# A change to a kernel

A Trainium2 kernel in raw Bass. Each change is traced through the code before it is run; then its result is given, and at the end why.

## The inputs

From the reference program:

~~~python
D_MODEL = 1024
BATCH = 1
SEQ = 128
DEPTH = 2
DEC_BATCH = 1
DEC_SEQ = 256
PAST_LEN = 128
GRID_W = 64
N_MIXERS = 2
N_A_LAYERS = (DEPTH + 1) // 2
N_B_LAYERS = DEPTH // 2
A_HEAD_DIM = 64
A_HEADS = D_MODEL // A_HEAD_DIM
A_KV_HEADS = 4
B_HEAD_DIM = 64
B_HEADS = D_MODEL // (2 * B_HEAD_DIM)
N_EXPERTS = 16
N_GROUPS = 4
EXPERTS_PER_GROUP = N_EXPERTS // N_GROUPS
TOP_K = 2
D_EXPERT = 512
N_MOD = 6
ROPE_THETA = 10000.0
Q_BLOCK = 128
EPS = 1e-6
kernel_name = 'hybrid_diffusion_gqa_diffattn_grouped_moe_step'
_drawn_inputs = setup_inputs
def setup_inputs(seed: int = 0) -> dict:
    key = jax.random.key(seed)
    ks = jax.random.split(key, 32)
    f32 = jnp.float32
    nrm = lambda k, shape, s: jax.random.normal(k, shape, f32) * s
    D = D_MODEL
    return {
        'x_prompt': nrm(ks[0], (BATCH, SEQ, D), 1.0),
        'x_sample': nrm(ks[1], (DEC_BATCH, DEC_SEQ, D), 1.0),
        'cache_k_a': nrm(ks[2], (DEC_BATCH, N_A_LAYERS, PAST_LEN, A_KV_HEADS, A_HEAD_DIM), 1.0),
        'cache_v_a': nrm(ks[3], (DEC_BATCH, N_A_LAYERS, PAST_LEN, A_KV_HEADS, A_HEAD_DIM), 1.0),
        'cache_k_b': nrm(ks[4], (DEC_BATCH, N_B_LAYERS, PAST_LEN, B_HEADS, 2, B_HEAD_DIM), 1.0),
        'cache_v_b': nrm(ks[5], (DEC_BATCH, N_B_LAYERS, PAST_LEN, B_HEADS, 2 * B_HEAD_DIM), 1.0),
        'c': nrm(ks[6], (DEC_BATCH, D), 1.0),
        'c_ctx': nrm(ks[7], (D,), 1.0),
        'w_mod': nrm(ks[8], (DEPTH, D, N_MOD * D), 0.5 * D ** -0.5),
        'b_mod': nrm(ks[9], (DEPTH, N_MOD * D), 0.02),
        'g_attn': 1.0 + nrm(ks[10], (DEPTH, D), 0.02),
        'g_ffn': 1.0 + nrm(ks[11], (DEPTH, D), 0.02),
        'w_qkv_a': nrm(ks[12], (N_A_LAYERS, D, (A_HEADS + 2 * A_KV_HEADS) * A_HEAD_DIM), D ** -0.5),
        'w_o_a': nrm(ks[13], (N_A_LAYERS, A_HEADS * A_HEAD_DIM, D), (A_HEADS * A_HEAD_DIM) ** -0.5),
        'g_q_a': 1.0 + nrm(ks[14], (N_A_LAYERS, A_HEAD_DIM), 0.02),
        'g_k_a': 1.0 + nrm(ks[15], (N_A_LAYERS, A_HEAD_DIM), 0.02),
        'w_qkv_b': nrm(ks[16], (N_B_LAYERS, D, 3 * D), D ** -0.5),
        'w_o_b': nrm(ks[17], (N_B_LAYERS, D, D), D ** -0.5),
        'lam_q1': nrm(ks[18], (N_B_LAYERS, B_HEAD_DIM), 0.1),
        'lam_k1': nrm(ks[19], (N_B_LAYERS, B_HEAD_DIM), 0.1),
        'lam_q2': nrm(ks[20], (N_B_LAYERS, B_HEAD_DIM), 0.1),
        'lam_k2': nrm(ks[21], (N_B_LAYERS, B_HEAD_DIM), 0.1),
        'g_sub_b': 1.0 + nrm(ks[22], (N_B_LAYERS, 2 * B_HEAD_DIM), 0.02),
        'w_router': nrm(ks[23], (D, N_EXPERTS), D ** -0.5),
        'b_router': nrm(ks[24], (N_EXPERTS,), 0.01),
        'w_gate': nrm(ks[25], (DEPTH, N_EXPERTS, D, D_EXPERT), D ** -0.5),
        'w_up': nrm(ks[26], (DEPTH, N_EXPERTS, D, D_EXPERT), D ** -0.5),
        'w_down': nrm(ks[27], (DEPTH, N_EXPERTS, D_EXPERT, D), D_EXPERT ** -0.5),
        'g_final': 1.0 + nrm(ks[28], (D,), 0.02),
    }
def setup_inputs(seed=0):
    import zlib
    import numpy as np
    out = dict(_drawn_inputs(seed))
    spreads = {}
    factors = {'g_attn': 2.943,
     'g_q_a': 8.0,
     'g_k_a': 3.014,
     'lam_q2': 2.893,
     'lam_k2': 2.685,
     'g_sub_b': 25.651,
     'g_final': 7.495,
     'cache_k_a': 8.0,
     'cache_v_a': 8.0,
     'cache_k_b': 8.0,
     'cache_v_b': 8.0}
    for name, (base, spread) in spreads.items():
        noise = np.random.default_rng([zlib.crc32(name.encode()), seed]).standard_normal(out[name].shape)
        drawn = base * np.exp(spread * noise) if base else spread * noise
        out[name] = __import__('jax').numpy.asarray(drawn.astype(out[name].dtype))
    for name, factor in factors.items():
        out[name] = (out[name] * factor).astype(out[name].dtype)
    return out
~~~

## The kernel

This version passes the check below. Parts that the changes do not touch are left out, as marked.

~~~python
from contextlib import ExitStack
import numpy as np
import concourse.bass as bass
from concourse import mybir
F32 = mybir.dt.float32
I32 = mybir.dt.int32
ALU = mybir.AluOpType
ACT = mybir.ActivationFunctionType
X = mybir.AxisListType.X
P = 128
D = 1024
NT = 3
KC = D // P
E = 16
NG = 4
GRID_W = 64
CAP = 64
# ... lines 18 to 24 left out
DEEP = 3
N_MOD = 6
C_ID, C_UP, C_ONE = 0, 128, 256
C_COS, C_SIN = 384, 512
C_REVE, C_REVG, C_THR, C_IOTA = 640, 656, 660, 665
C_TOK = C_IOTA + CAP
# ... lines 31 to 43 left out
C_PICK = C_WIDE + E
C_N = C_PICK + 3
# ... lines 46 to 91 left out
def hybrid_step_kernel(nc, t_):
    with ExitStack() as ctx:
# ... lines 94 to 96 left out
        def S(name):
            if name not in sems:
                sems[name] = ctx.enter_context(nc.semaphore(name))
            return sems[name]
        FIRST = dict(mod_ps=12, cols_turned=4, mod_sb=12, mod_stored=32, ld_gate_attn=32, ld_cache=32, xn_ready=3,
                     xn_turned=6, mod_bias=32, hT_dve=3, hT_act=3, qkv_done=9, qkv_copied=9, qk_ready=3, qk_turned=10, qkT_dve=5,
# ... lines 103 to 116 stand in the diff
            if name.endswith("_more"):
                return tile_sem(name, l), n
            return S(name), n + (FIRST[name] if l == 1 else 0)
        mod_d = nc.dram_tensor("mod_scratch", [2, 2, N_MOD * D], F32, kind="Internal").ap()
# ... lines 121 to 124 left out
        gate_bc = sb("gate_bc", [P, 2, D])
        gate_ffn = sb("gate_ffn", [P, 2, D])
        cf = sb("cf", [P, C_N])
# ... lines 128 to 134 left out
        ss = sb("ss", [P, 64])
        rs = sb("rs", [P, 64])
# ... lines 137 to 139 left out
        work = sb("work", [P, 19520])
# ... lines 141 to 144 left out
        rkm = sb("rkm", [P, E * NT])
        rkq = sb("rkq", [P, E * NT])
        rkx = sb("rkx", [P, NT])
        PS = ctx.enter_context(nc.psum_tensor("PS", [P, 8, 512], F32))
# ... lines 149 to 161 left out
        ident = cf[:, C_ID:C_ID + P]
        upper = cf[:, C_UP:C_UP + P]
        ones = cf[:, C_ONE:C_ONE + P]
        W_R1, W_R2, W_R3, W_V, W_KT, W_P, W_SQ = 0, 3072, 6144, 9216, 13312, 17408, 18944
# ... lines 166 to 173 left out
        oT = r3.rearrange("p (k n) -> p k n", k=KC)
        v = work[:, W_V:W_V + 4096].rearrange("p (t n) -> p t n", t=4)
        kc = gate_bc[:, 0, :]
        kT = work[:, W_KT:W_KT + 4096].rearrange("p (k n) -> p k n", k=KC)
        pr_ = work[:, W_P:W_P + 1536].rearrange("p (i m n) -> p i m n", i=2, m=2)
        gate_flat = gate_bc[:].rearrange("p a b -> p (a b)")
        pra = r2.rearrange("p (i m n) -> p i m n", i=4, m=2)
        ptt = gate_flat[:, 0:1536].rearrange("p (i m n) -> p i m n", i=2, m=2)
        zero = gate_flat[:, 1536:2048]
        lamv = gate_bc[:, 1, 0:256].rearrange("p (a b) -> p a b", a=4)
# ... lines 184 to 189 stand in the diff
        hTr = work[:, W_V + 1024:W_V + 3072].rearrange("p (i b n) -> p i b n", i=2, b=2)
        sbc = work[:, W_KT:W_KT + 4096].rearrange("p (v m n) -> p v m n", v=2, m=2)
        W_E, W_S = 3072, 3072 + 3 * SLOT
        xTp = gate_flat[:, 0:1024].rearrange("p (k n) -> p k n", k=KC)
        sg = gate_flat[:, 1024:1536].rearrange("p (b n) -> p b n", b=2)
        hE = gate_flat[:, 1536:2048].rearrange("p (b n) -> p b n", b=2)
        xTx = work[:, W_S:W_S + 512].rearrange("p (k n) -> p k n", k=KC)
        hTt = work[:, W_S + 512:W_S + 1024].rearrange("p (b c n) -> p b c n", b=2, c=2)
        ys = work[:, W_S + 1024:W_S + 2560].rearrange("p (b n) -> p b n", b=3)
        hotp = work[:, W_S + 2560:W_S + 2944].rearrange("p (t n) -> p t n", t=NT)
# ... lines 200 to 204 left out
        JOIN = (2, 4, 6)
# ... lines 206 to 211 left out
        def R(a, n):
            return rt[:, a:a + n]
# ... lines 214 to 273 left out
        def _(sp):
# ... lines 275 to 285 left out
            def part(l, i, m, half, before, e=None):
                w = (t_["w_gate"], t_["w_up"], t_["w_down"])[m]
                src = w[l, i:i + 1] if e is None else w[l, bass.ds(e, 1)]
                sp.wait_ge(*before)
                slot = 3 * (i % DEEP) + m
                to, sem = wE[i % DEEP][:, m, 2048 * half:2048 * (half + 1)], (w_second if half else w_ready)[slot]
                sp.dma_start(to, src.rearrange("a p n -> (a p) n")[:, 2048 * half:2048 * (half + 1)]).then_inc(sem, 16)
            PARTS = ((0, 0), (1, 0), (0, 1), (1, 1), (2, 0), (2, 1))
            def experts(l):
                early = ((0, 0), (0, 1), (1, 0), (1, 1), (0, 2), (1, 2)) if l == 0 else (
                    (0, 1), (1, 1), (1, 0), (0, 0), (0, 2), (1, 2))
                for i, m in early:
                    for half in range(2):
                        part(l, i, m, half, freed[3 * i + m])
                sp.wait_ge(*at("sq_ffn", l, NT))
                sp.wait_ge(*at("h_ready", l, 1))
                for m, half in PARTS:
                    part(l, 2, m, half, at("logits", l, NT))
                sp.wait_ge(*at("order_ready", l, 1))
                def next_parts(i, parts):
                    e = sp.value_load(eidi[0:1, i:i + 1], min_val=0, max_val=E - 1)
                    for m, half in parts:
                        left = ("gu" if m < 2 else "down") + ("_main" if half else "_half")
                        part(l, i, m, half, at(left, l, i + (1 - DEEP)), e)
                for i in range(DEEP, E):
# ... lines 311 to 320 left out
            for lo, hi in ((C_ID, C_UP), (C_G, C_QK)):
                sp.dma_start(cf[:, lo:hi], t_["params"][:, lo:hi]).then_inc(S("ld_par"), 16)
            for kind, l, j, _s in jobs:
                load(kind, l, j)
                if (kind, l, j) == ("qkv", 0, 0):
                    for lo, hi in ((C_UP, C_G), (C_QK, C_N)):
                        sp.dma_start(cf[:, lo:hi], t_["params"][:, lo:hi]).then_inc(S("ld_rest"), 16)
# ... lines 328 to 340 left out
        def _(pool):
# ... lines 342 to 380 left out
            def store_h(l):
                for t in range(NT):
                    pool.wait_ge(*at("h_ready", l, t + 1))
                    pool.dma_start(h_d[P * t:P * (t + 1), :], hperm[:, t, :]).then_inc(S("h_stored"), 16)
            def gather_x(l, pair):
                pool.wait_ge(*at("idx_ready", l, pair))
                if pair > 1:
                    pool.wait_ge(*at("x_picked_main", l, pair - 1))
# ... lines 389 to 393 left out
            def moe_dmas(l):
# ... lines 395 to 399 left out
                pool.wait_ge(*at("rows_ready", l, 1))
# ... lines 401 to 472 left out
        def _(pe):
# ... lines 474 to 477 left out
            def mod_slot(l, j, ks=range(KC)):
# ... lines 479 to 485 left out
                for k in ks:
                    for g in range(4):
                        mm = pe.matmul(PS[32 * g:32 * g + 32, 7, 0:P], cs[:, k, :],
# ... lines 489 to 491 left out
            def mod_sum(l, j):
                pe.wait_ge(S("mod_part"), summed_by(l, j))
                pe.wait_ge(*at("mod_sb", l, mod_nth(l, j)))
                for g in range(4):
                    for vec in range(2):
                        mm = pe.matmul(PS[32 * g:32 * g + 2, 7, 0:P], cf[:, C_PICK + 1 - vec:C_PICK + 3 - vec],
# ... lines 498 to 513 left out
            def first_projection():
                s = slot_ready("qkv", 0, 0)
                for half in range(2):
                    if half:
                        pe.wait_ge(w_second[s], 16)
                    for t in range(NT):
                        pe.wait_ge(*at("hT_act" if half else "hT_dve", 0, t + 1))
                        for k in range(4 * half, 4 * half + 4):
                            if t == 2 and k == 2:
                                turn_cols(0, 6, (1, 3))
                            mm = pe.matmul(PS[:, 2 * t, :], hT[:, k, P * t:P * (t + 1)], ring[:, s, 512 * k:512 * (k + 1)],
# ... lines 525 to 533 left out
            def add_rows(l, t):
                pe.wait_ge(*at("r_ready", l, t + 1))
                for g in range(2):
                    mm = pe.matmul(PS[:, JOIN[t] + g, :], ident, yk[0][:, t, 512 * g:512 * (g + 1)], start=False, stop=t > 0)
                if t:
                    mm.then_inc(S("joined"), 1)
            def project(l, kind, nslots, lhs, ready, within=None, first=0):
                for j in range(first, nslots):
                    s = slot_ready(kind, l, j)
                    for t in range(NT):
# ... lines 544 to 550 left out
                        for k in range(KC):
                            if within:
                                within(j, t, k)
                            mm = pe.matmul(PS[:, 2 * t, :], lhs[:, k, P * t:P * (t + 1)], ring[:, s, 512 * k:512 * (k + 1)],
# ... lines 555 to 592 left out
            def scores(l, i):
# ... lines 594 to 602 left out
                for m in range(2):
                    mm = pe.matmul(PS[:, 2 * (i % 2) + m, 0:nk], qT[64 * m:64 * m + 64, pr, P * t:P * (t + 1)],
# ... lines 605 to 619 left out
            def times_v(l, i):
# ... lines 621 to 627 left out
                for c, b in enumerate(bl):
                    if l:
                        mm = pe.matmul(PS[:, 6, 0:P], ptt[:, i % 2, 0, P * c:P * (c + 1)], v[:, b, P * pr:P * (pr + 1)],
                                       start=(c == 0), stop=(c == len(bl) - 1))
                        continue
                    for m in range(2):
                        g = 2 * (pr // 4) + m
                        mm = pe.matmul(PS[64 * m:64 * m + 64, 6, 0:P], v[:, b, 64 * g:64 * g + 64],
                                       ptt[:, i % 2, m, P * c:P * (c + 1)], start=(c == 0), stop=(c == len(bl) - 1))
                mm.then_inc(S("o_done"), 1)
# ... lines 638 to 679 left out
            def x_turn(l, t, sides):
                B = (1, 3) if t % 2 == 0 else (5, 7)
                for half in sides:
# ... lines 683 to 685 left out
                    if t == 2:
                        pe.wait_ge(*at("hr_dve" if half else "hr_act", l, 1))
# ... lines 688 to 691 left out
            def logits(l, t, sides=(0, 1)):
                if t == 0:
                    pe.wait_ge(S("cols_ready"), 3 * l + 3)
                for half in sides:
                    pe.wait_ge(*at("hr_dve" if half else "hr_act", l, t + 1))
                    for k in range(4 * half, 4 * half + 4):
                        mm = pe.matmul(PS[:, 6, E * t:E * (t + 1)], hTr[:, t % 2, half, P * (k % 4):P * (k % 4 + 1)],
                                       w2[:, min(t, 1), k, :], start=(k == 0), stop=(k == KC - 1))
                    if half:
                        mm.then_inc(S("logits"), 1)
            def beside_wo(l):
                def f(j, t, k):
                    if (j, t, k) == (1, 0, 6):
# ... lines 705 to 723 stand in the diff
            def experts(l):
                base = moe_base[l]
# ... lines 726 to 742 stand in the diff
                    for t in range(NT):
                        mm = pe.matmul(PS[:, 6, 0:1], hot[:, t, :], cf[:, C_TOK + t:C_TOK + t + 1],
                                       start=(t == 0), stop=(t == NT - 1))
                    mm.then_inc(S("idx_main"), 1)
                def turn_pair(pair):
                    pe.wait_ge(*at("idx_ready", l, pair))
                    pe.wait_ge(*at("x_rows", l, 16 * pair))
                    for k in range(KC):
                        tr = pe.transpose(PS[:, 0 if k < 4 else 6, P * (k % 4):P * (k % 4 + 1)], xrow[:, P * k:P * (k + 1)], ident)
                    tr.then_inc(S("x_picked_main"), 1)
                def pick_further(e, nth):
                    pe.wait_ge(*at("one_hot_more", l, nth + e))
                    for t in range(NT):
                        for g in range(2):
                            mm = pe.matmul(PS[CAP * g:CAP * (g + 1), 4, :], hotx[:, t, :], hperm[:, t, 512 * g:512 * (g + 1)],
                                           start=(t == 0), stop=(t == NT - 1))
                    mm.then_inc(tile_sem("x_picked_more", l), 1)
# ... lines 760 to 770 left out
                def gate_up(b, e, nth, between=None):
                    if b:
                        pe.wait_ge(*at("xT_more", l, nth))
                    elif e > 1:
                        pe.wait_ge(*at("xT_main", l, e // 2))
# ... lines 776 to 782 stand in the diff
                            weights(0, k // 4, e)
                            weights(1, k // 4, e)
                        for g in range(2):
                            mm = pe.matmul(PS[64 * g:64 * g + 64, 4 * b + 1, :],
                                           xTx[:, k, :] if b else xTp[:, k, CAP * (e % 2):CAP * (e % 2 + 1)],
                                           w[:, 0:2, 512 * k + 256 * g:512 * k + 256 * (g + 1)],
                                           start=(k == 0), stop=(k == KC - 1))
                        if k == 3 and not b:
                            mm.then_inc(S("gu_half"), 1)
                    mm.then_inc(tile_sem(f"gu_{tag(b)}", l), 1)
                def turn_w():
                    pe.wait_ge(*at("hot_scaled", l, 1))
                    for i in range(2):
                        for t in range(NT):
                            for g in range(2):
                                mm = pe.matmul(PS[CAP * g:CAP * (g + 1), 4 + i, P * t:P * (t + 1)],
                                               hotp[:, t, CAP * i:CAP * (i + 1)], ident, start=True, stop=True)
                    mm.then_inc(S("w_turned"), 1)
                def join(i, ts):
                    pe.wait_ge(*at("wT_ready", l, 1))
                    for t in ts:
                        vec = min(t, 1)
                        pe.wait_ge(*at("y_gated", l, 3 + vec if i else 2))
                        for g in range(2):
                            mm = pe.matmul(PS[:, JOIN[t] + g, :], wT[i][CAP * g:CAP * (g + 1), P * t:P * (t + 1)],
                                           ygate[vec][i][CAP * g:CAP * (g + 1), :], start=(i == 0 and (l, t) != (1, 2)),
                                           stop=(i == 1 and t == 0))
                        if i == 1 and t == 0:
                            mm.then_inc(S("joined"), 1)
# ... lines 812 to 816 left out
                def down(b, e, nth, bank=3):
                    if l == 0 and e == 0 and not b:
                        pe.wait_ge(S("cols_ready"), 5)
                    weights(2, 0, e)
                    pe.wait_ge(*at(f"hT_{tag(b)}", l, nth))
                    if b or e < E - 1:
                        pe.wait_ge(*at(f"y_{tag(b)}", l, nth))
                    w = wE[e % DEEP][:, 2, :]
                    for f in range(4):
                        if f == 2:
                            weights(2, 1, e)
                        for g in range(2):
                            mm = pe.matmul(PS[64 * g:64 * g + 64, 4 * b + bank, :],
                                           hTt[:, b, f % 2, 64 * (f // 2):64 * (f // 2) + 64],
                                           w[:, 1024 * f + 512 * g:1024 * f + 512 * (g + 1)], start=(f == 0), stop=(f == 3))
# ... lines 832 to 838 stand in the diff
                for e in range(E):
                    if e < E - 2:
                        nx = pe.value_load(nxi[0:1, e:e + 1], min_val=0, max_val=5)
                        with pe.If(nx > 0):
                            with pe.Fori(0, nx):
# ... lines 844 to 847 left out
                                gate_up(1, e, nth)
# ... lines 849 to 853 left out
                    if e in WIDE:
# ... lines 855 to 857 left out
                        down(0, e - 1, e)
                        turn_further(nth)
                        turn_pair((e + 1) // 2)
                        gate_up(1, e, nth)
                        gate_up(0, e, e + 1, lambda: turn_h(1, nth))
                        down(1, e, nth)
                        turn_h(0, e + 1)
# ... lines 865 to 876 stand in the diff
                    turn_h(0, e + 1, 2 if e < E - 1 else 0)
                    if e == E - 2 and l == 1:
                        carry(2)
                    if e == E - 1:
                        join(0, (1,))
                    if e >= E - 3:
                        down(0, e, e + 1, 3 if e < E - 1 else 1)
# ... lines 884 to 890 left out
            for l in range(2):
# ... lines 892 to 902 left out
                    for slot in MOD_BEFORE:
                        mod_slot(*slot)
                qk_transposes(l)
                attention(l)
# ... lines 907 to 917 stand in the diff
        def _(dve):
            chain = [0]
            def link(ins):
                chain[0] += 1
                ins.then_inc(S("dve_chain"), 1)
                dve.wait_ge(S("dve_chain"), chain[0])
            def done(ins, sem, n):
                sem = S(sem) if isinstance(sem, str) else sem
                ins.then_inc(sem, 1)
                dve.wait_ge(sem, n)
            roots = [0]
            def rstd(n, inv_n, o=0):
                roots[0] += 1
                dve.tensor_scalar(rs[:, o:o + n], ss[:, o:o + n], inv_n, EPS, ALU.mult, ALU.add).then_inc(S("var_ready"), 1)
# ... lines 932 to 935 left out
            def norm_attn(l, t):
# ... lines 937 to 939 left out
                dve.tensor_scalar(xn[:, t, :], src, rs[:, t:t + 1], None, ALU.mult).then_inc(S("xn_ready"), 1)
            def cols(l, bank, js):
# ... lines 942 to 947 left out
                for vec in range(2):
                    ins = dve.tensor_tensor(colp[:, vec, :, :].rearrange("p m (j g) -> p m j g", j=2)[:, :, j0:j1, :],
# ... lines 950 to 952 left out
                ks = slice(4 * j0, 4 * j1)
                for vec in range(2):
                    ins = dve.scalar_tensor_tensor(a1[:, vec, ks], colp[:, vec, 1, ks], 1.0, gcol[:, l, ks], ALU.add, ALU.mult)
# ... lines 956 to 963 left out
            def rope_tables():
                link(dve.tensor_scalar(gqk[:, 0, :], gqk[:, 0, :], 0.125, None, ALU.mult))
                for w in range(2):
                    for t in range(2):
# ... lines 968 to 970 left out
                        s4 = sin.rearrange("p (r f d) -> p r f d", r=2, f=2)
                        o4 = rope_qk[:, w, 1, t, :].rearrange("p (r f d) -> p r f d", r=2, f=2)
                        for f in range(2):
                            ins = dve.tensor_tensor(o4[:, :, f, :], s4[:, :, f, :], g4[:, :, 1 - f, :], ALU.mult)
# ... lines 975 to 977 left out
            def rope(dst, nh, cos, sin, end=link):
# ... lines 979 to 983 left out
                for rc in range(2):
                    for f in range(2):
                        sn = sin[:, 32 * rc + 16 * f:32 * rc + 16 * f + 16]
                        ins = dve.tensor_tensor(t5[:, rc::2, f, :], s5[:, rc::2, 1 - f, :],
# ... lines 988 to 990 left out
            def mod_parts(l, j):
# ... lines 992 to 999 left out
                for k in range(KC):
                    for vec in range(2):
                        w = ring[:, s, 512 * k:512 * (k + 1)]
                        to = part_sum(l, j, vec)
                        if k:
                            dve.wait_ge(S("mod_part"), before + 2 * k - 1 + vec)
                            dve.scalar_tensor_tensor(to, w, cs[:, k, vec:vec + 1], to, ALU.mult, ALU.add).then_inc(S("mod_part"), 1)
                        else:
                            dve.tensor_scalar(to, w, cs[:, k, vec:vec + 1], None, ALU.mult).then_inc(S("mod_part"), 1)
# ... lines 1009 to 1039 left out
            def qk_even(l):
                for n, (what, b, a, cnt) in enumerate(qk_groups(l)):
                    if n % 2 == 0:
                        dve.wait_ge(*at("qk_turned", l, n + 1))
                        evac_group(l, n, what, b, a, cnt, dve.tensor_copy).then_inc(S("qkT_dve"), 1)
# ... lines 1045 to 1085 left out
            def sub_var(o, n):
                roots[0] += 1
                dve.tensor_scalar(rs[:, o:o + n], ss[:, o:o + n], 1.0 / P, EPS, ALU.mult, ALU.add).then_inc(S("var_ready"), 1)
# ... lines 1089 to 1091 left out
            def sub_scale(n):
                t, half, heads = half_heads(n)
                o4 = q[:, t, half].rearrange("p (h d) -> p h d", h=4)
                ins = dve.tensor_tensor(o4, o4, rs[:, heads].unsqueeze(2).to_broadcast([P, 4, P]), ALU.mult)
# ... lines 1096 to 1126 left out
            def attn_to_ffn(l):
# ... lines 1128 to 1130 left out
                for j in range(2):
                    if j == 1:
                        ffn_cols(l)
                        dve.wait_ge(*at("ld_rows", l, 80))
                        for vec in range(2):
                            ins = dve.scalar_tensor_tensor(sbc[:, vec, 1, :], sbc[:, vec, 1, :], 1.0, gbc, ALU.add, ALU.mult)
                        link(ins)
# ... lines 1138 to 1151 stand in the diff
                turned = PS[:, 7, :].rearrange("p (m j g v c) -> p m j g v c", m=2, j=2, g=4, c=1)
                for vec in range(2):
                    ins = dve.tensor_tensor(colp2[:, vec, :, :].rearrange("p m (j g) -> p m j g", j=2),
                                            turned[:, :, :, :, vec, 0],
                                            bcol2[:, l, :, :].rearrange("p m (j g) -> p m j g", j=2), ALU.add)
                link(ins)
                for vec in range(2):
                    ins = dve.scalar_tensor_tensor(a2[:, vec, :], colp2[:, vec, 1, :], 1.0, gcol2[:, l, :], ALU.add, ALU.mult)
                link(ins)
                for vec in range(2):
                    for dst, by in ((w2, a2[:, vec, :]), (shifted, colp2[:, vec, 0, :])):
                        ins = dve.tensor_tensor(dst[:, vec], wr, by.unsqueeze(2).to_broadcast([P, KC, E]), ALU.mult)
# ... lines 1164 to 1168 left out
            def turned_x(l, t):
                dve.wait_ge(*at("hr_turned", l, 2 * t + 2))
                if t == 2:
                    dve.wait_ge(*at("logits", l, 1))
                dve.tensor_copy(hTr[:, t % 2, 1, :], PS[:, 3 if t % 2 == 0 else 7, :]).then_inc(S("hr_dve"), 1)
            def norm_ffn(l, t):
                turned_x(l, t)
                dve.wait_ge(*at("sq_ffn", l, t + 1))
                rstd(1, 1.0 / D, t)
                if t < 2:
                    scaled_x(l, t)
# ... lines 1180 to 1216 stand in the diff
                dve.tensor_tensor(p6[:, :, 3:5], s4[:, :, 0:2], s4[:, :, 2:4], ALU.add)
                dve.tensor_tensor(p6[:, :, 5:6], s4[:, :, 0:1], s4[:, :, 3:4], ALU.add)
# ... lines 1219 to 1243 stand in the diff
                dve.scalar_tensor_tensor(key, cnt, float(E), cf[:, C_KEY:C_KEY + E], ALU.mult, ALU.add)
                thr = cf[:, C_THR:C_THR + 5]
                c16 = cmp_.rearrange("p (e c) -> p e c", e=E)
                link(dve.tensor_tensor(c16, cnt.unsqueeze(2).to_broadcast([P, E, 5]),
                                       thr.unsqueeze(1).to_broadcast([P, E, 5]), ALU.is_gt))
                link(dve.tensor_reduce(nxe, c16, X, ALU.add))
                link(dve.tensor_tensor(ahead, key.unsqueeze(1).to_broadcast(sq), key.unsqueeze(2).to_broadcast(sq), ALU.is_gt))
                link(dve.tensor_reduce(R(O_POS, E), ahead, X, ALU.add))
                link(dve.tensor_tensor(takes, R(O_POS, E).unsqueeze(1).to_broadcast(sq),
                                       cf[:, C_RANK:C_RANK + E].unsqueeze(2).to_broadcast(sq), ALU.is_equal))
                link(dve.tensor_tensor(ahead, takes, nxe.unsqueeze(1).to_broadcast(sq), ALU.mult))
                link(dve.tensor_reduce(key, ahead, X, ALU.add))
                link(dve.tensor_tensor(key, key, cf[:, C_WIDE:C_WIDE + E], ALU.subtract))
                done(dve.tensor_scalar(nxi[:], key, 0.0, None, ALU.max), *at("nx_ready", l, 1))
                link(dve.tensor_tensor(ahead, takes, cf[:, C_IOTA:C_IOTA + E].unsqueeze(1).to_broadcast(sq), ALU.mult))
                link(dve.tensor_reduce(key, ahead, X, ALU.add))
                dve.tensor_scalar(eidi[:], key, -1.0, None, ALU.add).then_inc(S("order_ready"), 1)
# ... lines 1261 to 1277 left out
            def own_rows(l):
                t3 = lambda ap, n: ap.rearrange("p (t e) -> p t e", t=n)
                oh1, oh2 = R(216, 48), R(264, 48)
# ... lines 1281 to 1297 left out
            def rows(l):
                cc, rr, bs, jj, tl = R(406, 6), R(464, 6), R(470, 6), R(476, 6), R(482, 6)
                cmp_ = R(556, 80)
# ... lines 1301 to 1319 left out
                dve.tensor_scalar(rti[:], tl, float(NO_ROW), None, ALU.add).then_inc(S("rows_ready"), 1)
            def experts(l):
# ... lines 1322 to 1325 left out
                def take_pair(nth):
                    dve.wait_ge(*at("x_picked_main", l, nth))
                    dve.tensor_copy(xTp[:, 0:4, :], PS[:, 0, :].rearrange("p (k n) -> p k n", k=4))
                    dve.tensor_copy(xTp[:, 4:8, :], PS[:, 6, :].rearrange("p (k n) -> p k n", k=4)).then_inc(S("xT_main"), 1)
                def take_index(pair):
                    dve.wait_ge(*at("idx_main", l, pair))
                    dve.tensor_scalar(idxi[:, pair:pair + 1], PS[:, 6, 0:1], float(NO_ROW), None, ALU.add).then_inc(S("idx_ready"), 1)
# ... lines 1333 to 1338 left out
                def scale_hot():
                    h4 = hotp.rearrange("p t (i n) -> p t i n", i=2)
                    dve.tensor_tensor(h4, h4, wq.unsqueeze(3).to_broadcast([P, NT, 2, CAP]), ALU.mult).then_inc(S("hot_scaled"), 1)
# ... lines 1342 to 1346 left out
                def gated(b, nth):
# ... lines 1348 to 1388 left out
                def main(e):
                    pair = e // 2 + 1
# ... lines 1391 to 1525 left out
        def _(act):
            def square(tag, dst, t, src=None):
                act.activation(dst, x[:, t, :] if src is None else src, ACT.Square,
                               accum_out=ss[:, t:t + 1]).then_inc(S(f"sq_{tag}"), 1)
# ... lines 1530 to 1575 left out
            def square_heads(name, src, nh, o, copied):
                act.wait_ge(S("qkv_copied"), copied)
                for t in range(NT):
                    n = nh * 64
                    act.activation(sqb[:, o + n * t:o + n * (t + 1)], src[:, t, 0:n], ACT.Square).then_inc(S(name), 1)
            def qk_odd(l):
                for n, (what, b, a, cnt) in enumerate(qk_groups(l)):
                    if n % 2 == 1:
                        act.wait_ge(*at("qk_turned", l, n + 1))
                        src = PS[:, QK_BANK[n % 4], 0:P * cnt].rearrange("p (c n) -> p c n", c=cnt)
                        act.copy((kT if what == "k" else qT)[:, a:a + cnt, P * b:P * (b + 1)], src).then_inc(S("qkT_act"), 1)
# ... lines 1587 to 1607 left out
            def square_o(n):
# ... lines 1609 to 1612 left out
                act.activation(squares(n), q[:, t, half], ACT.Square).then_inc(S("o_squared"), 1)
# ... lines 1614 to 1638 left out
            def turned_x(l, t):
                act.wait_ge(*at("hr_turned", l, 2 * t + 1))
                if t == 2:
                    act.wait_ge(*at("logits", l, 1))
                act.copy(hTr[:, t % 2, 0, :], PS[:, 1 if t % 2 == 0 else 5, :]).then_inc(S("hr_act"), 1)
            def route(l):
                for t in range(NT):
# ... lines 1646 to 1662 stand in the diff
                HALVES = 32
                if l == 0:
                    act.wait_ge(S("y_cleared"), 16)
                act.copy(ss[0:1, 20:21], cf[0:1, 0:1]).then_inc(S("y_main"), 1)
                act.copy(ss[0:1, 21:22], cf[0:1, 0:1]).then_inc(tile_sem("y_more", l), 1)
                act.copy(ss[0:1, 22:23], cf[0:1, 0:1]).then_inc(tile_sem("y_stored_more", l), HALVES)
# ... lines 1669 to 1715 left out
                act.copy(ss[0:1, 23:24], cf[0:1, 0:1]).then_inc(S("more_stored"), 1)
# ... lines 1717 to 1797 left out
~~~

## The check

Each version is built for the chip and then run in the instruction-level simulator with its race detector on. The run must end, and the outputs must be finite and agree with the reference within bounds. A version can fail by a data race, a semaphore race, a deadlock, NaN or inf, wrong values, a read of memory that it has not written, or a refusal by the build. The simulator fills memory that was never written with NaN and refuses most reads of bytes that still belong to an earlier tile.

## Change 1, to the kernel above

~~~diff
--- before.py
+++ after.py
@@ -103,14 +103,14 @@
                      qkT_act=5, state_out=32, s_done=24, nm_ready=24, p_ready=24, p_turned=24, pT_act=24, pT_dve=24,
                      o_done=24, o_copied=24, o_ready=3, o_turned=0, oT_dve=0, oT_act=0, wo_done=6, wo_copied=6, x_attn=6,
                      sq_attn=3, sq_ffn=3, ld_rows=80, ld_gate_ffn=32, h_ready=3, hr_turned=6, hr_dve=3,
-                     hr_act=3, logits=3, lg_ready=1, sig_ready=1, oh_ready=1, ranks=2, nx_ready=1, order_ready=1, ranks_ready=1, rows_ready=1,
+                     hr_act=3, logits=3, lg_ready=2, sig_ready=2, oh_ready=2, ranks=3, nx_ready=1, order_ready=1, ranks_ready=1, rows_ready=1,
                      y_main=E - 1, y_gated=4, x_kept=1, r_ready=3, y_stored0=16 * (E - 2), y_stored1=16 * (E - 2),
                      more_stored=1, hot_scaled=1, w_turned=1, wT_ready=1, joined=3, ld_y0=32, ld_y1=32,
                      ld_y2=32, y_scaled=3, h_stored=48, idx_main=E // 2 - 1, idx_ready=E // 2 - 1,
                      x_rows=16 * (E // 2 - 1))
         FIRST |= {f"{x}_main": E for x in ("gu", "silu", "h", "h_turned", "hT", "down")}
-        FIRST |= dict(one_hot_main=E // 2, x_picked_main=E // 2 - 1, xT_main=E // 2 - 1, gu_half=E, down_half=E,
-                      pick_one=2, xT_one=2)
+        FIRST |= dict(one_hot_main=E // 2 + 1, x_picked_main=E // 2 - 1, xT_main=E // 2 - 1, gu_half=E, down_half=E,
+                      pick_one=4, xT_one=4)
         def tile_sem(name, l):
             return S(f"{name}{l}") if name.endswith("_more") else S(name)
         def at(name, l, n):
@@ -184,6 +184,7 @@
         sqb = work[:, W_KT:W_KT + 4096]
         tmp1 = work[:, W_P:W_P + 1024]
         tmp2 = work[:, W_P + 1024:W_P + 2048]
+        last_tmp = work[:, W_R2 + 2048:W_R2 + 3072]
         hperm = r1.rearrange("p (t n) -> p t n", t=NT)
         gbc = work[:, W_V:W_V + 1024]
         junk = [work[:, W_R2 + 1024 * t:W_R2 + 1024 * (t + 1)] for t in range(NT)]
@@ -705,19 +706,32 @@
                         sum_shifts(l)
                     if j == 1 and t and k == 2:
                         x_turn(l, t - 1, (0, 1))
-                    if j == 1 and t and k == 6:
+                    if (j, t, k) in ((1, 1, 6), (1, 2, 4)):
                         logits(l, t - 1)
                     if (j, t, k) == (1, 2, 7):
                         x_turn(l, 2, (0,))
                 return f
-            def stay_busy(n):
-                for i in range(n):
-                    pe.matmul(PS[:, 5, :], ident, x[:, 0, 512 * (i % 2):512 * (i % 2 + 1)], start=True, stop=True)
+            def ranks_ahead(l):
+                pe.wait_ge(*at("oh_ready", l, 1))
+                pe.matmul(PS[:, 2, 0:32], upper, R(0, 32), start=True, stop=False)
+                pe.matmul(PS[:, 2, 16:32], ones, R(0, 16), start=False, stop=True).then_inc(S("ranks"), 1)
+            def pick(t, k, start, stop):
+                return pe.matmul(PS[:, 0 if k < 4 else 7, P * (k % 4):P * (k % 4 + 1)], hperm[:, t, P * k:P * (k + 1)],
+                                 hotp[:, t, :], start=start, stop=stop)
+            def pick_ahead(l, ks):
+                pe.wait_ge(*at("one_hot_main", l, 1))
+                pe.wait_ge(*at("h_ready", l, 2))
+                for k in ks:
+                    for t in range(2):
+                        mm = pick(t, k, t == 0, t == 1)
+                    if k % 4 == 3:
+                        mm.then_inc(S("pick_one"), 1)
             def ranks(l):
-                pe.wait_ge(*at("oh_ready", l, 1))
-                pe.matmul(PS[:, 2, 0:48], upper, R(0, 48), start=True, stop=False)
-                pe.matmul(PS[:, 2, 16:48], ones, R(0, 32), start=False, stop=False)
-                pe.matmul(PS[:, 2, 32:48], ones, R(0, 16), start=False, stop=True).then_inc(S("ranks"), 1)
+                pe.wait_ge(*at("oh_ready", l, 2))
+                pe.matmul(PS[:, 2, 32:48], upper, R(32, 16), start=True, stop=False)
+                for t in range(2):
+                    mm = pe.matmul(PS[:, 2, 32:48], ones, R(16 * t, 16), start=False, stop=(t == 1))
+                mm.then_inc(S("ranks"), 1)
                 for t in range(NT):
                     mm = pe.matmul(PS[:, 4, 0:16], ones, R(16 * t, 16), start=(t == 0), stop=(t == NT - 1))
                 mm.then_inc(S("ranks"), 1)
@@ -726,17 +740,16 @@
                 second = [l * len(range(s // 3, E, DEEP)) + (s == place[("qkv", 0, 0)][0]) for s in range(3 * DEEP)]
                 def tag(b):
                     return "more" if b else "main"
-                def pick_first():
-                    pe.wait_ge(*at("one_hot_main", l, 1))
+                def pick_last():
+                    pe.wait_ge(*at("one_hot_main", l, 2))
+                    pe.wait_ge(*at("xT_one", l, 2))
                     pe.wait_ge(*at("h_ready", l, NT))
                     for k in range(KC):
-                        for t in range(NT):
-                            mm = pe.matmul(PS[:, 0 if k < 4 else 6, P * (k % 4):P * (k % 4 + 1)], hperm[:, t, P * k:P * (k + 1)],
-                                           hotp[:, t, :], start=(t == 0), stop=(t == NT - 1))
+                        mm = pick(NT - 1, k, True, True)
                         if k % 4 == 3:
                             mm.then_inc(S("pick_one"), 1)
                 def index_pair(pair):
-                    pe.wait_ge(*at("one_hot_main", l, pair + 1))
+                    pe.wait_ge(*at("one_hot_main", l, pair + 2))
                     if pair > 1:
                         pe.wait_ge(*at("xT_main", l, pair - 1))
                     hot = hot1 if pair == 1 else hotp
@@ -776,7 +789,7 @@
                     w = wE[e % DEEP]
                     for k in range(KC):
                         if k % 4 == 0 and e == 0 and not b:
-                            pe.wait_ge(*at("xT_one", l, k // 4 + 1))
+                            pe.wait_ge(*at("xT_one", l, k // 4 + 3))
                         if k == 4 and between:
                             between()
                         if k % 4 == 0:
@@ -832,7 +845,9 @@
                         if f == 1 and not b:
                             mm.then_inc(S("down_half"), 1)
                     mm.then_inc(tile_sem(f"down_{tag(b)}", l), 1)
-                pick_first()
+                pick_last()
+                gate_up(0, 0, 1)
+                index_pair(1)
                 pe.wait_ge(*at("nx_ready", l, 1))
                 more = pe.alloc_register(f"pe_more{l}")
                 pe.reg_mov(more, 0)
@@ -865,12 +880,15 @@
                         continue
                     if e % 2 == 0 and 0 < e < E - 2:
                         index_pair(e // 2 + 1)
-                    gate_up(0, e, e + 1, (lambda: index_pair(1)) if e == 0 else None)
+                    if e:
+                        gate_up(0, e, e + 1)
                     if e == E - 2:
                         turn_w()
+                    if e == 1:
+                        down(0, 0, 1)
                     if e % 2 and e < E - 1:
                         turn_pair((e + 1) // 2)
-                    if 0 < e < E - 2:
+                    if 1 < e < E - 2:
                         down(0, e - 1, e)
                     if e == E - 1:
                         join(0, (0,))
@@ -907,11 +925,13 @@
                 turn_ffn(l)
                 project(l, "wo", 2, oT, oT_ready(l), within=beside_wo(l))
                 logits(l, 2, (0,))
+                ranks_ahead(l)
                 x_turn(l, 2, (1,))
+                pick_ahead(l, (0, 1))
                 logits(l, 2, (1,))
+                pick_ahead(l, range(2, KC))
                 if l == 0:
                     turn_cols(1, 3)
-                stay_busy(6)
                 ranks(l)
                 experts(l)
         @block.vector
@@ -1138,14 +1158,20 @@
                     for t in range(NT):
                         n = NT * j + t
                         dve.wait_ge(*at("wo_done", l, n + 1))
-                        done(dve.tensor_tensor(tmp2[:, 0:512], PS[:, 2 * t, :], gate_bc[:, min(t, 1), 512 * j:512 * (j + 1)],
+                        gated = (last_tmp if n == 5 else tmp2)[:, 0:512]
+                        done(dve.tensor_tensor(gated, PS[:, 2 * t, :], gate_bc[:, min(t, 1), 512 * j:512 * (j + 1)],
                                                ALU.mult), *at("wo_copied", l, n + 1))
-                        done(dve.tensor_tensor(x[:, t, 512 * j:512 * (j + 1)], x[:, t, 512 * j:512 * (j + 1)], tmp2[:, 0:512],
+                        done(dve.tensor_tensor(x[:, t, 512 * j:512 * (j + 1)], x[:, t, 512 * j:512 * (j + 1)], gated,
                                                ALU.add), *at("x_attn", l, n + 1))
                         if j == 1:
                             if t == 0:
                                 router_bias(l)
+                            if t == 2:
+                                ranks_ahead(l)
                             norm_ffn(l, t)
+                            if t == 1:
+                                score(l, (0, 1))
+                                choose(l, 0, 2)
             def ffn_cols(l):
                 dve.wait_ge(S("cols_turned"), 3 * l + 3)
                 dve.wait_ge(S("mod_stored"), 32 * (l + 1))
@@ -1180,37 +1206,46 @@
                     shifted_x(l, t)
             def scaled_x(l, t):
                 vec = min(t, 1)
-                link(dve.scalar_tensor_tensor(tmp1[:], x[:, t, :], rs[:, t:t + 1], sbc[:, vec, 1, :], ALU.mult, ALU.mult))
+                link(dve.scalar_tensor_tensor(last_tmp if t == 2 else tmp1, x[:, t, :], rs[:, t:t + 1], sbc[:, vec, 1, :],
+                                              ALU.mult, ALU.mult))
             def shifted_x(l, t):
                 vec = min(t, 1)
-                done(dve.tensor_tensor(hperm[:, t, :], tmp1, sbc[:, vec, 0, :], ALU.add), *at("h_ready", l, t + 1))
+                done(dve.tensor_tensor(hperm[:, t, :], last_tmp if t == 2 else tmp1, sbc[:, vec, 0, :], ALU.add),
+                     *at("h_ready", l, t + 1))
             def one_hot(out, ranks):
                 return dve.tensor_tensor(out, cf[:, C_IOTA:C_IOTA + CAP].unsqueeze(1).unsqueeze(1).to_broadcast(out.shape),
                                          ranks.unsqueeze(3).to_broadcast(out.shape), ALU.is_equal)
             def hot_pair(l, i, ranks):
                 one_hot((hot1 if i == 1 else hotp).rearrange("p t (e n) -> p e t n", e=2),
                         ranks[:, 2 * NT * i:2 * NT * (i + 1)].rearrange("p (e t) -> p e t", e=2)).then_inc(S("one_hot_main"), 1)
-            def route(l):
-                scaled_x(l, 2)
-                dve.wait_ge(*at("logits", l, NT))
-                oh = R(0, 48)
-                sg_ = R(48, 48)
-                p6 = R(144, 72).rearrange("p (g c) -> p g c", g=12)
-                t3 = lambda ap, n: ap.rearrange("p (t e) -> p t e", t=n)
-                oh1, oh2 = R(216, 48), R(264, 48)
-                cnt = R(688 + 114, 16)
-                gs, gm, ing, t0 = R(360, 12), R(372, 3), R(375, 12), R(387, 12)
-                place4 = t3(R(416, 48), 12)
-                cand2 = R(748, 192)
-                cmp_ = R(818, 80)
-                for t in range(NT):
-                    ins = dve.scalar_tensor_tensor(sg_[:, E * t:E * (t + 1)], PS[:, 6, E * t:E * (t + 1)], rs[:, t:t + 1],
+            def hot_first(l, t0, t1):
+                out = hotp.rearrange("p t (e n) -> p e t n", e=2)[:, :, t0:t1, :]
+                return one_hot(out, rkm[:, 0:2 * NT].rearrange("p (e t) -> p e t", e=2)[:, :, t0:t1])
+            def rank(t0, t1):
+                t3 = lambda ap: ap.rearrange("p (t e) -> p t e", t=t1 - t0)
+                return dve.tensor_tensor(rkm[:].rearrange("p (e t) -> p t e", t=NT)[:, t0:t1, :],
+                                         t3(PS[:, 2, E * t0:E * t1]), t3(R(E * t0, E * (t1 - t0))), ALU.mult)
+            def ranks_ahead(l):
+                dve.wait_ge(*at("ranks", l, 1))
+                link(rank(0, 2))
+                hot_first(l, 0, 2).then_inc(S("one_hot_main"), 1)
+            def score(l, ts):
+                dve.wait_ge(*at("logits", l, ts[-1] + 1))
+                for t in ts:
+                    ins = dve.scalar_tensor_tensor(R(48 + E * t, E), PS[:, 6, E * t:E * (t + 1)], rs[:, t:t + 1],
                                                    cbc[:, min(t, 1), :], ALU.mult, ALU.add)
                 ins.then_inc(S("lg_ready"), 1)
-                dve.wait_ge(*at("sig_ready", l, 1))
-                s4 = sg_.rearrange("p (g c) -> p g c", g=12)
-                four = [P, 12, 4, 4]
-                beats, ties = R(556, 192).rearrange("p (g i j) -> p g i j", g=12, i=4), cand2.rearrange("p (g i j) -> p g i j", g=12, i=4)
+            def choose(l, ta, tb):
+                nt, ng = tb - ta, 4 * (tb - ta)
+                t3 = lambda ap, n: ap.rearrange("p (t e) -> p t e", t=n)
+                oh, sg_ = R(E * ta, E * nt), R(48 + E * ta, E * nt)
+                p6 = R(144 + 24 * ta, 24 * nt).rearrange("p (g c) -> p g c", g=ng)
+                gs, gm, ing, t0 = R(360 + 4 * ta, ng), R(372 + ta, nt), R(375 + 4 * ta, ng), R(387 + 4 * ta, ng)
+                place4 = t3(R(416 + E * ta, E * nt), ng)
+                dve.wait_ge(*at("sig_ready", l, 1 + ta // 2))
+                s4 = sg_.rearrange("p (g c) -> p g c", g=ng)
+                four = [P, ng, 4, 4]
+                beats, ties = (R(a + 64 * ta, 64 * nt).rearrange("p (g i j) -> p g i j", g=ng, i=4) for a in (556, 748))
                 s_i, s_j = s4.unsqueeze(3).to_broadcast(four), s4.unsqueeze(2).to_broadcast(four)
                 before = cf[:, C_BEFORE:C_BEFORE + 16].rearrange("p (i j) -> p i j", i=4).unsqueeze(1).to_broadcast(four)
                 dve.tensor_tensor(p6[:, :, 0:3], s4[:, :, 0:3], s4[:, :, 1:4], ALU.add)
@@ -1219,25 +1254,38 @@
                 link(dve.tensor_tensor(ties, s_j, s_i, ALU.is_equal))
                 dve.tensor_reduce(gs, p6, X, ALU.max)
                 link(dve.tensor_tensor(beats, s_j, s_i, ALU.is_gt))
-                dve.tensor_reduce(gm, t3(gs, 3), X, ALU.max)
+                dve.tensor_reduce(gm, t3(gs, nt), X, ALU.max)
                 link(dve.tensor_tensor(ties, ties, before, ALU.mult))
-                dve.tensor_tensor(t3(t0, 3), t3(gs, 3), gm.unsqueeze(2).to_broadcast([P, 3, NG]), ALU.is_equal)
+                dve.tensor_tensor(t3(t0, nt), t3(gs, nt), gm.unsqueeze(2).to_broadcast([P, nt, NG]), ALU.is_equal)
                 link(dve.tensor_tensor(beats, beats, ties, ALU.add))
-                dve.tensor_tensor(t3(t0, 3), t3(t0, 3),
-                                  cf[:, C_REVG:C_REVG + NG].unsqueeze(1).to_broadcast([P, 3, NG]), ALU.mult)
+                dve.tensor_tensor(t3(t0, nt), t3(t0, nt),
+                                  cf[:, C_REVG:C_REVG + NG].unsqueeze(1).to_broadcast([P, nt, NG]), ALU.mult)
                 link(dve.tensor_reduce(place4, beats, X, ALU.add))
-                link(dve.tensor_reduce(gm, t3(t0, 3), X, ALU.max))
-                link(dve.tensor_tensor(t3(ing, 3), t3(t0, 3), gm.unsqueeze(2).to_broadcast([P, 3, NG]), ALU.is_equal))
-                inside = ing.unsqueeze(2).to_broadcast([P, 12, 4])
-                dve.scalar_tensor_tensor(t3(oh, 12), place4, 1.5, inside, ALU.is_lt, ALU.mult).then_inc(S("oh_ready"), 1)
+                link(dve.tensor_reduce(gm, t3(t0, nt), X, ALU.max))
+                link(dve.tensor_tensor(t3(ing, nt), t3(t0, nt), gm.unsqueeze(2).to_broadcast([P, nt, NG]), ALU.is_equal))
+                inside = ing.unsqueeze(2).to_broadcast([P, ng, 4])
+                done(dve.scalar_tensor_tensor(t3(oh, ng), place4, 1.5, inside, ALU.is_lt, ALU.mult), *at("oh_ready", l, 1 + ta // 2))
+            def route(l):
+                score(l, (2,))
+                scaled_x(l, 2)
+                choose(l, 2, 3)
+                t3 = lambda ap, n: ap.rearrange("p (t e) -> p t e", t=n)
+                oh1, oh2 = R(216, 48), R(264, 48)
+                cnt = R(688 + 114, 16)
+                cmp_ = R(818, 80)
+                place4, inside = t3(R(416, 48), 12), R(375, 12).unsqueeze(2).to_broadcast([P, 12, 4])
                 shifted_x(l, 2)
-                dve.wait_ge(*at("ranks", l, 1))
-                done(dve.tensor_tensor(rkm[:].rearrange("p (e t) -> p t e", t=NT), t3(PS[:, 2, 0:48], 3), t3(oh, 3), ALU.mult),
-                     *at("ranks_ready", l, 1))
-                hot_pair(l, 0, rkm)
+                dve.wait_ge(*at("ranks", l, 2))
+                done(rank(2, 3), *at("ranks_ready", l, 1))
+                hot_first(l, 2, 3).then_inc(S("one_hot_main"), 1)
                 for k, o in enumerate((oh1, oh2)):
                     ins = dve.scalar_tensor_tensor(t3(o, 12), place4, float(k), inside, ALU.is_equal, ALU.mult)
-                dve.wait_ge(*at("ranks", l, 2))
+                for half in range(2):
+                    dve.wait_ge(*at("pick_one", l, half + 3))
+                    to = xTp[:, 4 * half:4 * half + 4, :]
+                    dve.tensor_tensor(to, to, PS[:, 7 if half else 0, :].rearrange("p (k n) -> p k n", k=4),
+                                      ALU.add).then_inc(S("xT_one"), 1)
+                dve.wait_ge(*at("ranks", l, 3))
                 link(dve.tensor_copy(cnt, PS[:, 4, 0:16]))
                 sq = [P, E, E]
                 key, nxe = R(O_KEY, E), R(O_NXE, E)
@@ -1646,17 +1694,22 @@
                     if t == 2:
                         turned_x(l, t)
                     act.wait_ge(*at("x_attn", l, NT + t + 1))
-                    act.activation(junk[t], x[:, t, :], ACT.Square, accum_out=ss[:, t:t + 1]).then_inc(S("sq_ffn"), 1)
+                    act.activation(hperm[:, t, :], x[:, t, :], ACT.Square, accum_out=ss[:, t:t + 1]).then_inc(S("sq_ffn"), 1)
                     root(1, t)
                     if t < 2:
                         turned_x(l, t)
-                act.wait_ge(*at("lg_ready", l, 1))
-                act.activation(R(48, 48), R(48, 48), ACT.Sigmoid).then_inc(S("sig_ready"), 1)
+                    if t:
+                        act.activation(ss[0:1, 26:27], cf[0:1, C_ONE:C_ONE + 1], ACT.Sigmoid)
+                        act.wait_ge(*at("lg_ready", l, t))
+                        scores = R(48, 32) if t == 1 else R(80, 16)
+                        act.activation(scores, scores, ACT.Sigmoid).then_inc(S("sig_ready"), 1)
+                    if t == 1:
+                        act.activation(ss[0:1, 27:28], cf[0:1, C_ONE:C_ONE + 1], ACT.Sqrt)
             def experts(l):
                 for half in range(2):
                     act.wait_ge(*at("pick_one", l, half + 1))
                     act.copy(xTp[:, 4 * half:4 * half + 4, :],
-                             PS[:, 6 if half else 0, :].rearrange("p (k n) -> p k n", k=4)).then_inc(S("xT_one"), 1)
+                             PS[:, 7 if half else 0, :].rearrange("p (k n) -> p k n", k=4)).then_inc(S("xT_one"), 1)
                 act.wait_ge(*at("nx_ready", l, 1))
                 more = act.alloc_register(f"act_more{l}")
                 act.reg_mov(more, 0)
~~~

### Trace

1. Hunks in order.
 - `FIRST`: the layer totals of `lg_ready`, `sig_ready`, `oh_ready` become 2, `ranks` 3, `one_hot_main` E//2+1 = 9, `pick_one` and `xT_one` 4.
 - New view `last_tmp = work[:, W_R2 + 2048:W_R2 + 3072]`, words 5120 to 6144 of `work`.
 - `beside_wo`: `logits(l, 1)` moves to (1, 2, 4). PE gains `ranks_ahead` (bank 2), `pick` and `pick_ahead` (banks 0, 7); `stay_busy` goes; `ranks` keeps only columns 32:48 of bank 2, plus bank 4.
 - PE `experts`: `pick_last`, then `gate_up(0, 0, 1)` and `index_pair(1)` before the loop; `index_pair` waits for `pair + 2`; `down(0, 0, 1)` at e = 1 goes before `turn_pair`.
 - DVE: the gating for n = 5 uses `last_tmp`; `score` and `choose` run for t = 0, 1 first and for t = 2 in `route`; `scaled_x` and `shifted_x` for t = 2 use `last_tmp`; DVE adds two halves into `xTp`.
 - ACT: squares go to `hperm`; two sigmoids plus two one-element activations; the second half of the first pick is read from bank 7.

2. Semaphore totals. `lg_ready`: `score` runs twice per layer, 2. `oh_ready`: `choose(l, 0, 2)` waits for 1 + 0 = 1 and `choose(l, 2, 3)` for 1 + 1 = 2. `ranks`: one from `ranks_ahead`, two from `ranks`, 3. `one_hot_main`: two `hot_first` and pairs 1 to 7, 9; pair 1 is the third increment, and `index_pair(1)` waits for 3. `pick_one`: two from `pick_ahead` (k = 3, 7), two from `pick_last`, 4. `xT_one`: two by ACT, two by DVE, 4; `gate_up` waits for 3 and 4. The totals agree.

3. Is there a cycle in the early half? PE at (1, 2, 4) waits for `hr_act` 2 and `hr_dve` 2. They need `x_turn(l, 1)`, issued at (1, 2, 2), and the t = 1 work of ACT and DVE, neither of which needs `wo_done` 6. DVE then waits for `logits` 2, raises `lg_ready` 1, and ACT raises `sig_ready` 1. `choose` raises `oh_ready` 1, which PE `ranks_ahead` meets after the projection. DVE at t = 2 needs `wo_done` 6, already issued, then `ranks` 1. PE next needs `x_attn` 6, given before DVE `ranks_ahead`. No cycle.

4. Is there one in the late half? PE `ranks` needs `oh_ready` 2, from `logits` 3, `lg_ready` 2 and `sig_ready` 2. `pick_last` needs `one_hot_main` 2, `h_ready` 3 and ACT's `xT_one` 2. ACT's two copies need only `pick_one` 1 and 2. DVE waits for `pick_one` 3 after it has given `one_hot_main` 2. This closes too.

5. Do PE and DVE meet in bank 6? DVE `score(l, (0, 1))` reads columns 0:32 while `logits(l, 2, (0,))` writes 32:48 of the same bank, a collision if unordered by the Trainium skill's PSUM page. That PE call waits for `hr_act` 3. ACT raises it in the t = 2 pass of its loop, after `act.wait_ge(*at("lg_ready", l, t))` for t = 1, which follows the DVE reads. Ordered.

6. Banks 2, 0 and 7. Bank 2: `ranks_ahead` follows `oh_ready` 1, later on DVE than the bank's `wo_copied` 5. In `ranks`, `start=True` clears bits and not data, by the PSUM page, so columns 0:32 survive; DVE has already linked its read of them before `oh_ready` 2. Bank 0: its last reader is n = 3, long before `one_hot_main` 1. Bank 7: `turned_x(l, 1)` on DVE read it before `hr_dve` 2, for which `logits(l, 1)` waited. `pick_last` overwrites both after `xT_one` 2, when ACT has copied them.

7. Scratch of `choose`. For ta = 0 `beats` and `ties` are R(556, 128) and R(748, 128); for ta = 2, R(684, 64) and R(876, 64). `place4` is R(416, 32), then R(448, 16), together the R(416, 48) that `route` reads later. No pieces of the two passes that must survive overlap.

8. ACT's square into `hperm[:, t, :]`: DVE overwrites the block in `shifted_x` only after `dve.wait_ge(*at("sq_ffn", l, t + 1))`. Ordered.

9. Who else holds words 5120 to 6144, the bytes of `last_tmp`? `W_E, W_S = 3072, 3072 + 3 * SLOT` sets three weight slots from word 3072, which is `W_R2`. `SLOT` and the definition of `wE` are left out. From the printed lines: `hotp` ends at W_S + 2944 and must stay in 19520 words, so SLOT is at most 4501. Each of an expert's `w_gate`, `w_up` and `w_down` has 4096 elements per partition. SP waits for `sq_ffn` NT and `h_ready` 1 before expert i = 2. The old squares lay in `junk`, words 3072 to 6144, and the last reader of the `vec` 0 half of `sbc`, words 13312 to 15360, ends with `h_ready` 1. Both waits fit a third expert at 3072 to 15360, that is SLOT = 4096. That also puts `hotp` at 17920, inside `tmp1`, which explains why `tmp1` was abandoned for t = 2. For any SLOT above 1024 the range covers `last_tmp`.

10. What orders those weights with `last_tmp`? SP runs:
 `sp.wait_ge(*at("sq_ffn", l, NT))`
 `sp.wait_ge(*at("h_ready", l, 1))`
 `part(l, 2, m, half, at("logits", l, NT))`
 With SLOT = 4096, part (0, 1) writes words 3072 + 2048 to 3072 + 4096, or 5120 to 7168. It is third of the six, and nothing but `logits` 3 holds it.

11. Uses of `last_tmp`. The n = 5 gating writes and reads it before `x_attn` 6. PE's `x_turn(l, 2, (1,))` and `logits` 3 come after that, so this use closes. The second use does not: `route` begins with `score(l, (2,))`, which itself waits for `logits` 3, then `scaled_x(l, 2)` writes all 1024 words of `last_tmp`. `choose(l, 2, 3)` runs about a dozen dependent instructions and a round trip to ACT, and only then `shifted_x(l, 2)` reads the words and gives `h_ready` 3.

12. Could SP's other waits cover it? `sq_ffn` 3 is ACT's square, before DVE's third root. `h_ready` 1 is the t = 0 block, since `at("h_ready", l, 1)` asks for the first of three. No SP wait asks for `h_ready` 3, and the diff has no SP hunk. `junk[2]` held the same words before, but its last write was ordered by `sq_ffn` NT. The move to `last_tmp` gave these bytes a later life that the old wait does not cover. The DMA write and the two DVE accesses all follow `logits` 3 and are mutually unordered, in layer 0 already.

13. Remaining places. `xTp` is gate row 0, last read by the n = 3 gating, so early copies into it are safe. `hotp` in `tmp1`: `shifted_x(l, 1)` finished under `done` before the first `hot_first`. `down(0, 0, 1)` keeps its own waits.

14. Weighing: counts, queues and banks close. The open place is `last_tmp` against the third expert's weights. If the DMA lands between write and read, h of the last token block would also be wrong, or the weights overwritten, but the detector objects to the missing order first. The residual doubt is the unprinted placement of `wE`. The forecast is a data race in SBUF.

Verdict before the run: it fails with a data race (chance of passing: 7 in 100).

### Result

The version failed with a data race.

~~~text
RaceCondition: Single-core race (core 0)
WRITE(work) without proper synchronization with prior op WRITE(work) which is DVE instruction #279, but this WRITE is only synchronized with DVE instructions through #275. The current op is SDMA packets on HWDGE queue of SP (qSPDynamicHW) engines 0,1,2,3,4,5,6,7,8,9,10,11,12,13,14,15 (#44 on engine 0).
Prior Instruction I-8370 : DVE TensorScalarPtr out=[dt.float32@work_set+5120:[[19520, 128], [1, 1024]]] in=[dt.float32@x_set+2048:[[3072, 128], [1, 1024]], dt.float32@rs_set+2:[[64, 128], [1, 1]], dt.float32@work_set+16384:[[19520, 128], [1, 1024]]] op0=AluOpType.mult reverse0=False op1=AluOpType.mult reverse1=False apply_transpose=False is_tensor_scalar_addr=False is_scalar_tensor_tensor=True is_tensor_tensor_scan=False negate_second_output=False  update:S[dve_chain]++1
Current Instruction I-128 :  SP DMACopy wait:S[logits]>=3 out=[dt.float32@work_set+5120:[[19520, 128], [1, 2048]]] in=[dt.float32@in_w_gate_dram_set+1050624:[[4096, 128], [1, 2048]]] queue=qSPDynamicHW mode=Copy oob_is_err=True cce_op=AluOpType.bypass single_packet=False ant_dge_precooked=True  update:S[w_second6]+=16
~~~

## Trying a fix

Steps 10 to 12 found it: DVE #279 is `scaled_x(l, 2)`, work+5120, the DMA is part (0, 1), SLOT 4096. With SP's waits for that part unchanged, that value must outlive `logits` 3 outside wE[2]. The hoisted `gate_up(0, 0, 1)` slips likewise: `gu_half`/`gu_main` 1 precede e=0's further tiles, which still read wE[0].

~~~diff
--- before.py
+++ after.py
@@ -307,5 +307,5 @@
                     e = sp.value_load(eidi[0:1, i:i + 1], min_val=0, max_val=E - 1)
                     for m, half in parts:
-                        left = ("gu" if m < 2 else "down") + ("_main" if half else "_half")
+                        left = ("gu" if m < 2 and i > DEEP else "down") + ("_main" if half else "_half")
                         part(l, i, m, half, at(left, l, i + (1 - DEEP)), e)
                 for i in range(DEEP, E):
@@ -1207,9 +1207,9 @@
             def scaled_x(l, t):
                 vec = min(t, 1)
-                link(dve.scalar_tensor_tensor(last_tmp if t == 2 else tmp1, x[:, t, :], rs[:, t:t + 1], sbc[:, vec, 1, :],
+                link(dve.scalar_tensor_tensor(hperm[:, t, :] if t == 2 else tmp1, x[:, t, :], rs[:, t:t + 1], sbc[:, vec, 1, :],
                                               ALU.mult, ALU.mult))
             def shifted_x(l, t):
                 vec = min(t, 1)
-                done(dve.tensor_tensor(hperm[:, t, :], last_tmp if t == 2 else tmp1, sbc[:, vec, 0, :], ALU.add),
+                done(dve.tensor_tensor(hperm[:, t, :], hperm[:, t, :] if t == 2 else tmp1, sbc[:, vec, 0, :], ALU.add),
                      *at("h_ready", l, t + 1))
             def one_hot(out, ranks):
~~~

`hperm[:, 2, :]` is free after `sq_ffn` 3, and its readers wait for `h_ready` 3, so the product can stay there and be shifted in place. The n = 5 use of `last_tmp` ends before `logits` 3. For expert 3, `down_half` and `down_main` 1 come after the further tiles of e = 0; the down parts already wait for them, so a deadlock is unlikely. No count changes. Left-out lines around the hoisted `index_pair(1)` could hide a bank fault. Chance of passing: 66 in 100.

The patched version passed the check.

The race is cured: `last_tmp` no longer holds the t = 2 product after `logits` 3, the early weight loads stay, and the patched version was not run on a chip. No run tested the patch's first hunk (`i > DEEP`) alone and no message named it. It holds expert 3's gate and up loads until `down(0, 0, 1)` has given `down_half` 1 and `down_main` 1. Its need is a guess: it turns on `nx` at e = 0 and on left-out lines.

## Why change 1 failed

The rule comes from the code and the message: a DMA into reused bytes must be ordered after their last use. A wait that the temporary's own writer also passes first, here `logits` 3, cannot give that order.

Before the change t = 2 used `tmp1`, from word 17408, outside the third expert's weights.

The Trainium skill's overview calls unsynchronised access to the same memory a real hazard: on a chip, `hperm` could take weight values, or `scaled_x` could overwrite gate weights (not run).

The trace in hindsight. Steps 9 to 12 decided it, with the right part, words and missing wait. Step 9 took SLOT = 4096 and the placement of `wE` as a guess from left-out lines; the start and length in the message confirm the range used.

False words. Step 1: "two one-element activations"; the Sigmoid one runs at t = 1 and t = 2 and the Sqrt one at t = 1, three per layer. Step 10: "nothing but `logits` 3 holds it"; `sq_ffn` NT and `h_ready` 1 are also waited for, as step 12 says. Step 12: "mutually unordered"; `link` orders `scaled_x` before `shifted_x`, and only the DMA is unordered against both.

The trace did not weigh the hoisted `gate_up(0, 0, 1)` against the reload of `wE[0]`. No run showed a fault there, and since the patch changed that wait too, its pass does not settle the question. The pass supports the early-pick and semaphore closures.

To carry over. When a change moves a temporary into bytes that a prefetch DMA will later fill, find the last use of the temporary and check that something the DMA waits for is raised after it. A wait that the temporary's own writer also passes first orders nothing between them.
